# A change to a kernel

A Trainium2 kernel in raw Bass. Each change is traced through the code before it is run; then its result is given, and at the end why.

## The inputs

From the reference program:

~~~python
D_MODEL = 1024
BATCH = 1
SEQ = 512
DEPTH = 2
DEC_BATCH = 8
DEC_SEQ = 16
PAST_LEN = 512
CHUNK = 64
N_MIXERS = 2
N_A_LAYERS = (DEPTH + 1) // 2
N_B_LAYERS = DEPTH // 2
A_HEADS = 16
A_HEAD_DIM = D_MODEL // A_HEADS
A_WIDTH = A_HEADS * A_HEAD_DIM
A_PAST_CHUNKS = 8
A_PAST = A_PAST_CHUNKS * CHUNK
A_BAND = A_PAST + CHUNK
REL_CLIP = 128
B_HEADS = 16
B_KV_HEADS = 4
B_HEAD_DIM = D_MODEL // B_HEADS
B_GROUP = B_HEADS // B_KV_HEADS
IDX_HEADS = 8
IDX_DIM = 64
TOPK_MAX = 256
B_QBLOCK = 64
B_Q = B_HEADS * B_HEAD_DIM
B_KV = B_KV_HEADS * B_HEAD_DIM
B_QI = IDX_HEADS * IDX_DIM
B_SPLITS = [B_Q, B_Q + B_KV, B_Q + 2 * B_KV, B_Q + 2 * B_KV + B_QI, B_Q + 2 * B_KV + B_QI + IDX_DIM]
B_IN = B_Q + 2 * B_KV + B_QI + IDX_DIM + IDX_HEADS
D_FF = 2816
ALPHA = (2.0 * DEPTH) ** 0.25
BETA = (8.0 * DEPTH) ** -0.25
LN_EPS = 1e-5
kernel_name = 'hybrid_streaming_encoder_step'
_drawn_inputs = setup_inputs
def setup_inputs(seed: int = 0) -> dict:
    key = jax.random.key(seed)
    ks = jax.random.split(key, 20)
    f32 = jnp.float32
    n_a_cache = min(A_PAST, PAST_LEN)
    def nrm(k, shape, scale):
        return jax.random.normal(k, shape, f32) * scale
    a_w_in = nrm(ks[8], (N_A_LAYERS, D_MODEL, 3 * A_WIDTH), D_MODEL ** -0.5)
    a_w_in = a_w_in.at[..., 2 * A_WIDTH:].multiply(BETA)
    b_w_in = nrm(ks[11], (N_B_LAYERS, D_MODEL, B_IN), D_MODEL ** -0.5)
    b_w_in = b_w_in.at[..., B_Q + B_KV:B_Q + 2 * B_KV].multiply(BETA)
    return {
        'x_prompt': nrm(ks[0], (BATCH, SEQ, D_MODEL), 1.0),
        'x_sample': nrm(ks[1], (DEC_BATCH, DEC_SEQ, D_MODEL), 1.0),
        'cache_a_k': nrm(ks[2], (N_A_LAYERS, DEC_BATCH, n_a_cache, A_HEADS, A_HEAD_DIM), 1.0),
        'cache_a_v': nrm(ks[3], (N_A_LAYERS, DEC_BATCH, n_a_cache, A_HEADS, A_HEAD_DIM), BETA),
        'cache_b_k': nrm(ks[4], (N_B_LAYERS, DEC_BATCH, PAST_LEN, B_KV_HEADS, B_HEAD_DIM), 1.0),
        'cache_b_v': nrm(ks[5], (N_B_LAYERS, DEC_BATCH, PAST_LEN, B_KV_HEADS, B_HEAD_DIM), BETA),
        'cache_b_idx': nrm(ks[6], (N_B_LAYERS, DEC_BATCH, PAST_LEN, IDX_DIM), 1.0),
        'ln_g': 1.0 + nrm(ks[7], (DEPTH, 3, D_MODEL), 0.02),
        'ln_b': nrm(ks[13], (DEPTH, 3, D_MODEL), 0.02),
        'ffn_w_gate': nrm(ks[14], (DEPTH, 2, D_MODEL, D_FF), D_MODEL ** -0.5),
        'ffn_w_up': nrm(ks[15], (DEPTH, 2, D_MODEL, D_FF), D_MODEL ** -0.5),
        'ffn_w_down': nrm(ks[16], (DEPTH, 2, D_FF, D_MODEL), BETA * D_FF ** -0.5),
        'a_w_in': a_w_in,
        'a_rel_bias': nrm(ks[9], (N_A_LAYERS, A_HEADS, 2 * REL_CLIP + 1), 0.5),
        'a_w_out': nrm(ks[10], (N_A_LAYERS, A_WIDTH, D_MODEL), BETA * A_WIDTH ** -0.5),
        'b_w_in': b_w_in,
        'b_w_out': nrm(ks[12], (N_B_LAYERS, B_Q, D_MODEL), BETA * B_Q ** -0.5),
    }
def setup_inputs(seed=0):
    import zlib
    import numpy as np
    out = dict(_drawn_inputs(seed))
    spreads = {}
    factors = {'cache_a_k': 3.735, 'cache_a_v': 2.944, 'a_rel_bias': 4.789}
    for name, (base, spread) in spreads.items():
        noise = np.random.default_rng([zlib.crc32(name.encode()), seed]).standard_normal(out[name].shape)
        drawn = base * np.exp(spread * noise) if base else spread * noise
        out[name] = __import__('jax').numpy.asarray(drawn.astype(out[name].dtype))
    for name, factor in factors.items():
        out[name] = (out[name] * factor).astype(out[name].dtype)
    return out
~~~

## The kernel

This version passes the check below. Parts that the changes do not touch are left out, as marked.

~~~python
from contextlib import ExitStack
import concourse.bass as bass
from concourse import mybir
from concourse.alu_op_type import AluOpType as ALU
ACT = mybir.ActivationFunctionType
F32 = mybir.dt.float32
F32R = mybir.dt.float32r
ds = bass.ds
P = 128
BIG = 1e30
TAKEN = -3e38
def row(t, i):
# ... lines 13 to 15 left out
def hybrid_encoder_step(nc, io):
    SEQ, D = io["x_prompt"].shape[1:]
    NB, NT = io["x_sample"].shape[:2]
    F = io["ffn_w_gate"].shape[3]
    PAST = io["cache_a_k"].shape[2]
    H, DH = io["cache_a_k"].shape[3:]
    KV = io["cache_b_k"].shape[3]
    IH = io["b_w_in"].shape[2] - D - 2 * KV * DH
    IH = (IH - DH) // (DH + 1)
    CLIP = (io["a_rel_bias"].shape[2] - 1) // 2
    KD = D // P
    QT = SEQ // P
    TT = QT + NB * NT // P
    T = TT * P
    TH = T // 2
# ... lines 31 to 46 left out
    NORM_OF = [0, 2, 3, 5]
# ... lines 48 to 53 left out
    SETS = DP // 2 + 1
    KH = KD // 2
    RING = 7
    FIRST = (0, 5, 3, 1, 2, 4, 6)
    X_OF = (0, 3, 4, 2, 5, 1, 6)
# ... lines 59 to 63 left out
    NSUM = KD - 2
# ... lines 65 to 67 left out
    def op_pair(kind, dp, j):
        if dp == 0:
            return 2 * FIRST.index(j) + kind
        at = ((0, RING + KD), (2 * RING + KD, 3 * RING + KD))[(dp - 1) % 2][kind]
        return 2 * RING + CYCLE * ((dp - 1) // 2) + at + j
    def op_down(g, d):
        return 2 * RING + CYCLE * g + (RING if g < SETS - 1 else 0) + d
    def load_pair(kind, dp):
        if dp == 0:
            return kind
        at = ((0, 1 + KH), (2 + KH, 3 + KH))[(dp - 1) % 2][kind]
        return 2 + (4 + KH) * ((dp - 1) // 2) + at
# ... lines 80 to 97 left out
    with ExitStack() as ctx:
        def sb(name, shape, dt=F32, c=ctx):
            return c.enter_context(nc.sbuf_tensor(name, shape, dt))
        def sem(name):
            return ctx.enter_context(nc.semaphore(name))
        def sems(name):
            return [sem(f"{name}{s}") for s in range(2)]
        xres = sb("xres", [P, KD, T])
        raw2 = sb("raw2", [P, 2, KD * 2 * P])
        wh4 = sb("wh4", [P, 4, KH * P], F32R)
        wl4 = sb("wl4", [P, 4, KH * P], F32R)
        raw = [raw2[:, s, 0:KD * P].rearrange("p (k c) -> p k c", c=P) for s in range(2)]
        wh, wl = ([w[:, 2 * s:2 * s + 2, :].rearrange("p a (k c) -> p (a k) c", c=P) for s in range(2)] for w in (wh4, wl4))
        ident = sb("ident", [P, P])
        one = sb("one", [P, P])
        eps = sb("eps", [P, 1])
        g_t = sb("g_t", [P, 6 * KD])
        b_t = sb("b_t", [P, 6 * KD])
        nat = sb("nat", [P, 2, T])
        big = sb("big", [P, 8, T])
        mx = sb("mx", [P, 2])
# ... lines 119 to 126 stand in the diff
        prob = [big[:, 2, :], big[:, 3, :]]
        prob_t = sq
        v_new = [big[:, 5, :], big[:, 4, :]]
        xnat = big[:, :, :].rearrange("p a n -> p (a n)").rearrange("p (j d) -> p j d", d=D)
        def quarters(i):
            return big[:, i:i + 2, :].rearrange("p a (c n) -> p (a c) n", c=2)
        c_buf = [quarters(2), quarters(0)]
        sil, hf = quarters(4), quarters(6)
        front = big[:, 0:4, :].rearrange("p a n -> p (a n)")
        back = big[:, 6:8, :].rearrange("p a n -> p (a n)")
        spare = nat[:, :, :].rearrange("p a n -> p (a n)")
        at_mx, at_sum, at_inv = (sb(n, [P, 4, 2]) for n in ("at_mx", "at_sum", "at_inv"))
        same_t = sb("same_t", [P, P])
        rep = sb("rep", [8, P])
        nslope = sb("nslope", [P, H])
        nslope_s = sb("nslope_s", [P, 2])
        nsl8 = sb("nsl8", [8, 2])
        frame = sb("frame", [P, 1])
        top8 = sb("top8", [P, 4, 8])
        R0 = 88064
        def layout(name, first, second, fill=True, third=()):
            with ExitStack() as c:
                got = [sb(n, s, d, c) for n, s, d in first]
                used = 0
                for n, s, d in first:
# ... lines 152 to 156 left out
                if not fill:
                    return got + [sb(n, s, d, c) for n, s, d in third]
                if used < R0:
                    sb(f"{name}_pad", [P, (R0 - used) // 4], F32, c)
                return got + [sb(n, s, d, c) for n, s, d in second]
# ... lines 162 to 169 left out
        xh, xl = layout("std", [("std_gap", [P, R0 // 4], F32)], [("xh", [P, KD, T], F32R), ("xl", [P, KD, T], F32R)])[1:]
        (a_qT, a_kT, a_v, a_kc_t, a_toep, a_bias_s, a_qb, a_kc, a_vc, a_pt) = layout(
            "a", [("a_qT", [P, KD, T], F32), ("a_kT", [P, KD, T], F32), ("a_v", [P, TT, D], F32),
                  ("a_kc_t", [P, 2, 4, NK], F32), ("a_toep", [P, 2, SEQ], F32),
                  ("a_bias_s", [P, 2, NK], F32), ("a_qb", [P, 2, P], F32)],
            [("a_kc", [P, 2, KT_, D // 2], F32), ("a_vc", [P, 2, KT_, D // 2], F32), ("a_pt", [P, 4, SEQ], F32)])
        (b_qT, b_kT, b_v, qiT, kiT, w_nat, dist, seen, b_mask_s, work, ki_c, ki_ct, lw, qib,
         b_kdup, b_kc_t, b_qb, b_kc, b_vc, b_pt) = layout(
            "b", [("b_qT", [P, KD, T], F32), ("b_kT", [P, 2, T], F32), ("b_v", [P, TT, KV * DH], F32),
                  ("qiT", [P, 4, T], F32), ("kiT", [P, T], F32), ("w_nat", [P, TT, IH], F32),
# ... lines 180 to 184 left out
        ps = ctx.enter_context(nc.psum_tensor("ps", [P, 8, 512], F32))
# ... lines 186 to 190 left out
        w_lo = sems("w_lo")
        mm_done = sems("mm_done")
        out_taken = sems("out_taken")
        f_raw = sems("f_raw")
        f_hi, f_lo, f_s, f_mm = (sem(n) for n in ("f_hi", "f_lo", "f_s", "f_mm"))
        f_snap, f_c11, f_c12, f_c22, f_c21 = (sem(n) for n in ("f_snap", "f_c11", "f_c12", "f_c22", "f_c21"))
        silu_done, h_done, h_hi, h_lo = (sem(n) for n in ("silu_done", "h_done", "h_hi", "h_lo"))
        f_dn, f_c12a = sem("f_dn"), sem("f_c12a")
        t_done, th_ready, tl_ready = (sem(n) for n in ("t_done", "th_ready", "tl_ready"))
        x_in = sems("x_in")
        ln_in = sem("ln_in")
        s_const = sem("s_const")
        zsum_done = sem("zsum_done")
# ... lines 204 to 210 stand in the diff
        rstd_done = sem("rstd_done")
        centred = sem("centred")
        scaled = sem("scaled")
        x_ready = sem("x_ready")
        xh_ready = sem("xh_ready")
        xl_ready = sem("xl_ready")
        s_ln = sem("s_ln")
        y_turned = sem("y_turned")
        y_copied = sem("y_copied")
        x_turned = sem("x_turned")
        nat_stored = sems("nat_stored")
        v_stored = sem("v_stored")
        nat_turned = sems("nat_turned")
# ... lines 224 to 322 left out
        def x_res(k):
            return xres[:, k, 0:TH] if k < KH else two(xres[:, k, :])
# ... lines 325 to 340 left out
        spread_ps = [flat[:, 2048:2048 + T], flat[:, 3072:3072 + T]]
# ... lines 342 to 368 left out
        def pipelined(e, lags, body, peel=0):
# ... lines 370 to 373 left out
            first = max((max(lags) + 1) // 2 * 2, peel)
            for t in range(first):
                step(t, t % 2, lambda d: t // 2 + d, lambda lag: t >= lag)
            with e.Fori(first // 2, NB) as b:
# ... lines 378 to 383 left out
        def _(sp):
            sp.dma_start(lnraw[:, 0, :], io["ln_g"].rearrange("l j (k p) -> (l j k) p", p=P)).then_inc(ln_in, 16)
            sp.dma_start(lnraw[:, 1, :], io["ln_b"].rearrange("l j (k p) -> (l j k) p", p=P)).then_inc(ln_in, 16)
            for half in range(2):
                c = slice(D // 2 * half, D // 2 * (half + 1))
                sp.dma_start(xnat[:, 0:TT - 1, c], io["x_prompt"].rearrange("o (j p) d -> p (o j) d", p=P)[:, :, c]).then_inc(x_in[half], 16)
                sp.dma_start(xnat[:, TT - 1, c], io["x_sample"].rearrange("b t d -> (b t) d")[:, c]).then_inc(x_in[half], 16)
# ... lines 391 to 402 left out
            def store_rows(i):
                r = STEP * i
                sp.dma_start(bass.AP(tensor=skewed.tensor, offset=r * (L_EXT + P + 1),
                                     ap=[[P * (L_EXT + P), H], [L_EXT + P + 1, STEP], [1, L_EXT]]),
                             tab[0:H, :].unsqueeze(1).to_broadcast([H, STEP, L_EXT])).then_inc(tab_stored, 16)
            def ffn(f, skip=0):
# ... lines 409 to 425 left out
                def down_step(g, d):
                    load = load_down(g, d)
                    first, tiles = set_tiles(g)
                    if d % 2 == 0:
                        space(load)
                        sp.dma_start(raw2[:, load % 2, 0:tiles * 2 * P].rearrange("p (k c) -> p k c", c=2 * P),
                                     wd[:, first:first + tiles, P * d:P * (d + 2)]).then_inc(f_raw[load % 2], 16)
# ... lines 433 to 448 left out
            def cached(m):
# ... lines 450 to 453 left out
                def unit(b, s, k):
                    waits = not isinstance(b, int) or b > 0
                    if k == 0:
                        if waits:
                            for bank in {kx_bank(m, s, p) for p in range(mix["pairs"])}:
                                p, ago = (2 + bank, 4) if m == 0 else (0, 1)
                                sp.wait_ge(kx_done[bank], kx_index(m, b, s, p) + (1 - ago))
# ... lines 461 to 475 left out
                def first():
# ... lines 477 to 481 left out
                return first, others
# ... lines 483 to 507 left out
            first, others = cached(0)
# ... lines 509 to 517 left out
            first()
# ... lines 519 to 525 left out
            q0, k0, v0, i0 = 0, D, D + KV * DH, D + 2 * KV * DH
# ... lines 527 to 559 left out
            first, others = cached(1)
            first()
# ... lines 562 to 565 left out
            for k in range(KD):
                sp.wait_ge(y_copied, k + 1)
                c = slice(P * k, P * (k + 1))
                store_tile(k % 2, P, io["y_prompt"][0, :, c].rearrange("(j p) c -> p j c", p=P),
                           io["y_sample"][:, :, c].rearrange("b t c -> (b t) c"))
            for s in range(2):
                sp.wait_ge(nat_stored[s], 32 * ([6, 5][s] + KD // 2))
        @block.gpsimd
        def _(pool):
            for s in range(2):
                pool.sem_inc(w_lo[s], 1)
            for s in (pnorm_done, pnorm_done):
                pool.sem_inc(s, 1)
# ... lines 579 to 585 stand in the diff
                pool.wait_ge(w_hi[s], n + 1)
                nc.gpsimd.tensor_tensor(wl[s][:, 0:kt, :], raw[s][:, 0:kt, :], wh[s][:, 0:kt, :].bitcast(F32),
                                        ALU.subtract).then_inc(w_lo[s], 1)
            def steps(base, count, kt, kt_next):
                if count > 1:
                    with pool.Fori(0, count - 1) as i:
                        for s in range(2):
                            split_low(s, i + (base + 1), kt)
                if kt_next:
                    for s in range(2):
                        split_low(s, base + count, kt_next)
            def x_low(base):
                for k in range(KD - 2):
                    pool.wait_ge(xh_ready, base + k + 1)
                    pool.wait_ge(x_ready, base + k + 1)
                    nc.gpsimd.tensor_tensor(xl[:, k, :], xres[:, k, :], xh[:, k, :].bitcast(F32),
                                            ALU.subtract).then_inc(xl_ready, 1)
            def x_low_blocks(base):
                for k in range(KD):
                    pool.wait_ge(xh_ready, base + k + 1)
                    pool.wait_ge(x_ready, base + k + 1)
                    nc.gpsimd.tensor_tensor(x_block(xbl, k), x_res(k), x_block(xbh, k).bitcast(F32),
                                            ALU.subtract).then_inc(xl_ready, 1)
# ... lines 609 to 632 left out
            def scale_probs(m, u):
# ... lines 634 to 636 left out
                for r in range(2):
                    pr = prob_buf(m, u, r)[:, 0:w]
                    nc.gpsimd.tensor_scalar(pr, pr, at_inv[:, u % 4, r:r + 1], 1.0, ALU.mult, ALU.mult).then_inc(at_normed, 1)
            def slope_bias(u):
# ... lines 641 to 644 left out
                for r in range(2):
                    h = 2 * t + r
                    nc.gpsimd.tensor_scalar(bias_buf(u, r)[:, 0:w], seen[:, off:off + w], nslope[:, h:h + 1], 1.0,
                                            ALU.mult, ALU.mult).then_inc(bias_ready, 1)
            def normalise(m):
                for u in range(UNITS_S):
# ... lines 651 to 655 left out
                    nc.gpsimd.tensor_scalar(pr, pr, rinv[:, u % 2:u % 2 + 1], 1.0, ALU.mult, ALU.mult).then_inc(pnorm_done, 1)
            def mask_bias(u, cg):
                pool.wait_ge(mask_loaded[u % 2], 16 * (u // 2 + 1))
                pool.wait_ge(score_done, cg + 1)
                nc.gpsimd.tensor_scalar(nat[:, u % 2, 0:NK], b_mask_s[:, u % 2, :], nslope_s[:, u % 2:u % 2 + 1], 1.0,
                                        ALU.mult, ALU.mult).then_inc(bias_ready, 1)
# ... lines 662 to 701 left out
                if u + 2 < NU:
                    slope_bias(u + 2)
            normalise(1)
            steps(b_out, B_OUT, KD, None)
            x_low_blocks(5 * KD)
        @block.scalar
        def _(act):
            def split_high(s, n, kt):
                act.wait_ge(raw_loaded[s], n * 16 + 16)
                act.wait_ge(mm_done[s], n + 1)
                nc.scalar.activation(wh[s][:, 0:kt, :], raw[s][:, 0:kt, :], ACT.Copy).then_inc(w_hi[s], 1)
            def square_of(n, d, norm):
                act.wait_ge(out_taken[d % 2], n + 2)
# ... lines 715 to 720 stand in the diff
                        d = 2 * i + s
                        if i < DOWN - 1:
                            split_high(s, base + i + 1, KD)
                        elif s == 0:
                            high(f, 0)
                        else:
                            for q in range(1, 5):
                                high(f, q)
                        square_of(base + i, d, norm)
                for q in range(5, RING):
                    high(f, q)
            def high(f, q):
                a, x, j = operand[q]
# ... lines 734 to 754 left out
            def ffn(f, finish):
# ... lines 756 to 788 left out
                def late_h(q):
                    a, dp, j = operand[q]
                    if a == 1 and j == 6:
                        high_h(f, dp)
                def down_step(g, d):
                    q = op_down(g, d)
                    act.wait_ge(f_mm, OPS * f + q + 1)
                    if q + RING < OPS:
                        high(f, q + RING)
                    if g == SETS - 1:
                        L = NORM_OF[f]
                        act.wait_ge(f_dn, KD * (SETS * f + g) + d + 1)
                        act.wait_ge(h_lo, DP * (f + 1))
# ... lines 802 to 807 stand in the diff
                def finish(d):
                    if d >= KD - 2:
                        s = d - (KD - 2)
                        act.wait_ge(f_mm, OPS * f + OPS - 1 + s)
                        split_high(s, n, KD)
                return finish
            def to_ffn(f):
                def finish(d):
                    for q in {3: (0,), 4: (1,), 5: (2,), 6: (3, 4), 7: (5, 6)}.get(d, ()):
# ... lines 817 to 826 stand in the diff
                    if split:
                        src = sq[:, k % 2, 0:TH] if k < KH else two(sq[:, k % 2, :])
                        nc.scalar.activation(x_block(xbh, k), src, ACT.Identity, scale=g, bias=b).then_inc(xh_ready, 1)
                    elif not last:
                        nc.scalar.activation(xh[:, k, :], sq[:, k % 2, :], ACT.Identity, scale=g, bias=b).then_inc(xh_ready, 1)
                    nc.scalar.activation(xres[:, k, :], sq[:, k % 2, :], ACT.Identity, scale=g, bias=b).then_inc(x_ready, 1)
                    if last and k >= 1:
                        y_out(k - 1)
                if last:
                    y_out(KD - 1)
            def y_out(k):
                act.wait_ge(y_turned, k + 1)
                act.wait_ge(nat_stored[k % 2], 32 * ([6, 5][k % 2] + k // 2))
# ... lines 840 to 854 left out
            def exps(cg, s, w):
# ... lines 856 to 858 left out
                nc.scalar.activation(prob[s][:, 0:w], score[s][:, 0:w], ACT.Exp, bias=mx[:, s:s + 1], scale=-1.0,
                                     accum_out=rsum[:, s:s + 1]).then_inc(exp_done, 1)
            def prompt(m):
                for u in range(NU + 4):
                    if u < NU:
                        U, w = m * NU + u, P * (u % QT + 1)
                        for r in range(2):
# ... lines 866 to 869 left out
                            nc.scalar.activation(pr, pr, ACT.Exp, bias=at_mx[:, u % 4, r:r + 1], scale=-1.0,
# ... lines 871 to 916 left out
            for k in range(KD):
# ... lines 918 to 923 left out
                nc.scalar.activation(xres[:, k, :], src, ACT.Copy).then_inc(x_ready, 1)
# ... lines 925 to 978 left out
        def _(dve):
            def slopes():
                dve.wait_ge(const_b, 19 + H)
                for s in range(2):
                    if s:
                        dve.wait_ge(slope_mm, 1)
                    nc.vector.tensor_tensor_reduce(out=top8[0:8, s, :], in0=ident[0:8, 0:8], in1=nslope[0:8, 8 * s:8 * s + 8],
                                                   scale=1.0, scalar=0.0, op0=ALU.mult, op1=ALU.add,
                                                   accum_out=nsl8[:, s:s + 1]).then_inc(slope_mm, 1)
                dve.wait_ge(slope_mm, 3)
                nc.vector.tensor_copy(nslope_s[:], ps[:, 5, 0:2]).then_inc(s_const, 1)
            def add_stats(L, d, taken, count):
                if d < KD - 1:
                    dve.wait_ge(taken, count)
                    if d:
                        if d > 1:
                            dve.wait_ge(zsum_done, NSUM * L + d - 1)
                        nc.vector.tensor_tensor(zsum, xres[:, 0, :] if d == 1 else zsum, xres[:, d, :],
                                                ALU.add).then_inc(zsum_done, 1)
                        dve.wait_ge(sq_done, L * KD + d + 1)
                        if d > 1:
                            dve.wait_ge(qsum_done, NSUM * L + d - 1)
                        nc.vector.tensor_tensor(qsum, sq[:, 0, :] if d == 1 else qsum, sq[:, d % 2, :],
                                                ALU.add).then_inc(qsum_done, 1)
            def down(base, norm, f):
                for i in range(DOWN):
                    for s in range(2):
                        d, z = 2 * i + s, xres[:, 2 * i + s, :]
                        if i == DOWN - 1:
                            sums(f, s, 0)
# ... lines 1009 to 1012 left out
                        nc.vector.scalar_tensor_tensor(out=two(z), in0=two(z), scalar=ALPHA, in1=out2(s),
                                                       op0=ALU.mult, op1=ALU.add).then_inc(out_taken[s], 1)
                        add_stats(norm, d, out_taken[s], base + i + 2)
            def sums(f, kind, dp):
                load = load_pair(kind, dp)
                n = 4 * (2 * DP * f + pair_no(kind, dp))
                a11, a21, a12, a22 = (quarter_of(load, h, c) for h, c in ((0, 0), (0, 1), (1, 0), (1, 1)))
                s1, s2, s3, s4 = (sum_of(kind, dp, i) for i in range(4))
                dve.wait_ge(f_raw[load % 2], raw_count(f, load))
                if f or dp:
                    dve.wait_ge(f_lo, OPS * f + op_pair(kind, dp, 0) - 2)
                nc.vector.tensor_tensor(s1, a21, a22, ALU.add).then_inc(f_s, 1)
                nc.vector.tensor_tensor(s3, a11, a21, ALU.subtract).then_inc(f_s, 1)
                dve.wait_ge(f_s, n + 1)
                nc.vector.tensor_tensor(s2, s1, a11, ALU.subtract).then_inc(f_s, 1)
                dve.wait_ge(f_s, n + 3)
                nc.vector.tensor_tensor(s4, a12, s2, ALU.subtract).then_inc(f_s, 1)
            def low(f, q):
                dve.wait_ge(f_hi, OPS * f + q + 1)
                k = tiles_of(q)
                nc.vector.tensor_tensor(low_of(q)[:, 0:k, :], weights_of(q), high_of(q)[:, 0:k, :].bitcast(F32),
                                        ALU.subtract).then_inc(f_lo, 1)
            def diff(f, base, i):
                lo, hi = xres[:, 0:KH, :], xres[:, KH:KD, :]
# ... lines 1037 to 1041 left out
                nc.vector.tensor_tensor(tt[:, i, :, :], x, y, ALU.subtract).then_inc(t_done, 1)
            def low_diff(f, i):
                dve.wait_ge(th_ready, 4 * f + i + 1)
                nc.vector.tensor_tensor(xbl[:, 3 + i, :, :], tt[:, i, :, :], xbh[:, 3 + i, :, :].bitcast(F32),
                                        ALU.subtract).then_inc(tl_ready, 1)
            def ffn(f, base):
                def pair_step(kind, dp, j):
# ... lines 1049 to 1063 left out
                    if j == 6 and kind:
# ... lines 1065 to 1071 left out
                        nc.vector.scalar_tensor_tensor(out=hf, in0=sil, scalar=0.5, in1=c, op0=ALU.mult,
                                                       op1=ALU.mult).then_inc(h_done, 1)
# ... lines 1074 to 1082 left out
                def next_operand(q):
                    if q + RING < OPS:
                        a, x, j = operand[q + RING]
                        if a < 2 and x and j == 0:
                            sums(f, a, x)
                        low(f, q + RING)
                def low_h(dp):
                    dve.wait_ge(h_hi, DP * f + dp + 1)
                    nc.vector.tensor_tensor(h_tiles(hl, dp), hf, h_tiles(hh, dp).bitcast(F32), ALU.subtract).then_inc(h_lo, 1)
# ... lines 1092 to 1095 left out
                def down_step(g, d):
                    q = op_down(g, d)
                    z, L, n = xres[:, d, :], NORM_OF[f], KD * (SETS * f + g) + d
                    b = down_bank(d)
                    dve.wait_ge(f_mm, OPS * f + q + 1)
                    nc.vector.scalar_tensor_tensor(out=two(z), in0=two(z), scalar=ALPHA if g == 0 else 1.0,
                                                   in1=ps[:, b:b + 2, 0:TH], op0=ALU.mult, op1=ALU.add).then_inc(f_dn, 1)
                    next_operand(q)
                    if g == SETS - 1:
                        add_stats(L, d, f_dn, n + 1)
                        if f == 1 and d in (1, 2):
                            sums(f + 1, d - 1, 0)
                        if f == 1:
                            for q in {4: (0,), 5: (1, 2), 6: (3, 4)}.get(d, ()):
                                low(f + 1, q)
                diff(f, base, 0)
                ffn_order(pair_step, down_step)
            def norm(L, last=False, split=None):
                def centre(k):
                    nc.vector.tensor_tensor(xres[:, k, :], xres[:, k, :], spread_ps[0], ALU.subtract).then_inc(centred, 1)
# ... lines 1116 to 1130 stand in the diff
                    dve.wait_ge(centred, L * KD + k + 1)
                    if k >= 2:
                        dve.wait_ge(x_ready, (L + 1) * KD + k - 1)
                    nc.vector.tensor_tensor(sq[:, k % 2, :], xres[:, k, :], spread_ps[1], ALU.mult).then_inc(scaled, 1)
                if last or split:
                    return
                base = (L + 1) * KD
                dve.wait_ge(xl_ready, base + KD - 2)
                for k in range(KD - 2, KD):
                    dve.wait_ge(xh_ready, base + k + 1)
                    dve.wait_ge(x_ready, base + k + 1)
                    nc.vector.tensor_tensor(xl[:, k, :], xres[:, k, :], xh[:, k, :].bitcast(F32), ALU.subtract).then_inc(xl_ready, 1)
            def keys(m, n, i, t, stores):
# ... lines 1144 to 1154 left out
            def bias_scores(cg, s, w, scores, bias, out=None):
# ... lines 1156 to 1158 left out
                nc.vector.tensor_tensor_reduce(out=(score[s] if out is None else out)[:, 0:w], in0=scores, in1=bias,
                                               scale=-1.0, scalar=3e38, op0=ALU.add, op1=ALU.min, accum_out=mx[:, s:s + 1]).then_inc(score_done, 1)
            def bias_pair(m, u):
                U, t, qt = m * NU + u, u // QT, u % QT
                w = P * (qt + 1)
                for r in range(2):
                    if m == 0:
                        if qt == 0:
                            dve.wait_ge(bias_ready, 2 * t + r + 1)
                        bias = toep_buf(t, r)[:, SEQ - w:SEQ]
                    else:
                        dve.wait_ge(bias_ready, H + 2 * u + r + 1)
                        bias = bias_buf(u, r)[:, 0:w]
# ... lines 1172 to 1174 left out
                    nc.vector.tensor_tensor_reduce(out=prob_buf(m, u, r)[:, 0:w], in0=ps[:, 2 * (u % 2) + r, 0:w], in1=bias,
                                                   scale=-1.0, scalar=3e38, op0=ALU.add, op1=ALU.min,
                                                   accum_out=at_mx[:, u % 4, r:r + 1]).then_inc(at_biased, 1)
            def invert_sums(m, u):
# ... lines 1179 to 1182 left out
                nc.vector.reciprocal(at_inv[:, u % 4, :], at_sum[:, u % 4, :]).then_inc(at_inverted, 1)
# ... lines 1184 to 1192 left out
            def attention(m):
# ... lines 1194 to 1208 left out
                def unit(b, s, k):
# ... lines 1210 to 1230 left out
                    elif k == 2:
# ... lines 1232 to 1236 left out
                        nc.vector.reciprocal(rinv[:, s:s + 1], rsum[:, s:s + 1]).then_inc(rinv_done, 1)
# ... lines 1238 to 1252 left out
                for k in range(KD):
                    nc.vector.tensor_copy(xh[:, k, :], mix["qT"][:, k, :]).then_inc(oh_ready, 1)
                    dve.wait_ge(oh_ready, m * KD + k + 1)
                    nc.vector.tensor_tensor(xl[:, k, :], mix["qT"][:, k, :], xh[:, k, :].bitcast(F32),
                                            ALU.subtract).then_inc(ol_ready, 1)
            def selection():
                dve.wait_ge(dist_done, 4)
                nc.vector.scalar_tensor_tensor(out=dist[:], in0=dist[:], scalar=-1.0, in1=dist[:], op0=ALU.mult,
                                               op1=ALU.max).then_inc(cut_done, 1)
                nc.vector.tensor_tensor_reduce(out=qib_scratch, in0=same_t[:, 0:NT], in1=b_mask_s[:, 1, 0:NT], scale=1.0,
                                               scalar=0.0, op0=ALU.mult, op1=ALU.add, accum_out=frame[:]).then_inc(cut_done, 1)
# ... lines 1264 to 1267 left out
                nc.vector.scalar_tensor_tensor(out=b_mask_s[:, 0, :], in0=b_mask_s[:, 0, :], scalar=-1.0,
                                               in1=b_mask_s[:, 0, :], op0=ALU.mult, op1=ALU.max).then_inc(cut_done, 1)
# ... lines 1270 to 1280 left out
                nc.vector.tensor_tensor(lw[:].rearrange("p (b x) -> p b x", x=P + NT)[:, :, 0:NT],
                                        ps[:, 2, 0:P].rearrange("p (b x) -> p b x", x=NT),
                                        same_t[:].rearrange("p (b x) -> p b x", x=NT), ALU.mult).then_inc(lw_ready, 1)
# ... lines 1284 to 1293 left out
                for i in range(3 * IH):
# ... lines 1295 to 1300 left out
                    if h == 0:
                        nc.vector.tensor_scalar(wk, score[i % 2][:, 0:w], w_nat[:, q, 0:1], None, ALU.mult).then_inc(ix_acc, 1)
                    else:
                        dve.wait_ge(ix_acc, i)
                        nc.vector.scalar_tensor_tensor(out=wk, in0=score[i % 2][:, 0:w], scalar=w_nat[:, q, h:h + 1],
                                                       in1=wk, op0=ALU.mult, op1=ALU.add).then_inc(ix_acc, 1)
# ... lines 1307 to 1336 left out
                for x in range(4):
                    nc.vector.tensor_scalar(outs[x], tiles[x], TAKEN / 2, BIG, ALU.is_gt, ALU.mult).then_inc(seen_done, 1)
# ... lines 1339 to 1348 left out
            sums(0, 0, 0)
            sums(0, 1, 0)
# ... lines 1351 to 1355 left out
            nc.vector.tensor_copy(tab[0:H, 0:NK - CLIP], rb[:, 0:1].to_broadcast([H, NK - CLIP])).then_inc(tab_built, 1)
            dve.wait_ge(s_ln, 1)
            nc.vector.tensor_copy(g_t[:], ps[:, 4, 0:6 * KD]).then_inc(s_const, 1)
            nc.vector.tensor_copy(b_t[:], ps[:, 4, 64:64 + 6 * KD]).then_inc(s_const, 1)
# ... lines 1360 to 1376 left out
            for s in range(2):
                dve.wait_ge(w_hi[s], b_out + 1)
                nc.vector.tensor_tensor(wl[s][:, 0:KD, :], raw[s][:, 0:KD, :], wh[s][:, 0:KD, :].bitcast(F32),
                                        ALU.subtract).then_inc(w_lo[s], 1)
# ... lines 1381 to 1389 left out
        def _(pe):
            def unit(s, n, kt, xa, xb):
                pe.wait_ge(w_lo[s], n + 2)
                pe.wait_ge(out_taken[s], n + 1)
                for k in range(kt):
                    for j, (w, x) in enumerate(((wh[s], xa), (wh[s], xb), (wl[s], xa))):
                        for c in range(2):
                            mm = nc.tensor.matmul(ps[:, 2 * s + c, 0:TH], w[:, k, :], x[:, k, TH * c:TH * (c + 1)],
                                                  start=k == 0 and j == 0, stop=k == kt - 1 and j == 2)
                mm.then_inc(mm_done[s], 1)
            def first_pair(n, high, low, base):
                def products(s, parts, k, last=False):
                    for w, x in parts:
                        for c in range(2):
                            mm = nc.tensor.matmul(ps[:, 2 * s + c, 0:TH], w[:, k, :], x[:, k, TH * c:TH * (c + 1)],
                                                  start=k == 0 and w is wh[s] and x is xh, stop=last and x is xl)
                    if last:
                        mm.then_inc(mm_done[s], 1)
# ... lines 1408 to 1419 left out
            def pairs(base, first, count, kt, xa, xb):
                if count > first:
                    with pe.Fori(first, count) as i:
                        for s in range(2):
                            unit(s, i + base, kt, xa, xb)
            def ffn(f, base):
                def pair_step(kind, dp, j):
                    q, no = op_pair(kind, dp, j), 2 * DP * f + pair_no(kind, dp)
                    bank, x = 3 * kind + (0, 1, 0, 1, 0, 2, 0)[j], X_OF[j]
                    if dp == 0 and j == 3:
                        bank = 6 + kind
# ... lines 1431 to 1445 left out
                    if dp == 0 and j in (0, 5):
                        k0 = base + (KH if j == 5 else 0)
                        for k in range(KH):
                            pe.wait_ge(xh_ready, k0 + k + 1)
                            for w in (wh_, wl_):
                                nc.tensor.matmul(ps[:, bank, 0:TH], w[:, k, :], xbh[:, x, k, :], start=k == 0 and w is wh_,
                                                 stop=False)
                        for k in range(KH):
                            pe.wait_ge(xl_ready, k0 + k + 1)
                            mm = nc.tensor.matmul(ps[:, bank, 0:TH], wh_[:, k, :], xbl[:, x, k, :], start=False,
                                                  stop=k == KH - 1)
                    else:
                        for k in range(KH):
                            for i, (w, xb) in enumerate(((wh_, xbh), (wh_, xbl), (wl_, xbh))):
                                mm = nc.tensor.matmul(ps[:, bank, 0:TH], w[:, k, :], xb[:, x, k, :],
                                                      start=starts and k == 0 and i == 0, stop=k == KH - 1 and i == 2,
                                                      skip_group_check=not starts)
                    mm.then_inc(f_mm, 1)
                def down_products(g, d, first, last, tiles):
                    q, b = op_down(g, d), down_bank(d)
                    wh_, wl_ = high_of(q), low_of(q)
                    for k in range(first, last):
                        for i, (w, x) in enumerate(((wh_, hh), (wh_, hl), (wl_, hh))):
                            for c in range(2):
                                mm = nc.tensor.matmul(ps[:, b + c, 0:TH], w[:, k, :], x[:, k, TH * c:TH * (c + 1)],
                                                      start=k == 0 and i == 0, stop=k == tiles - 1 and i == 2)
                    return mm
# ... lines 1473 to 1490 left out
                        if d == 1:
                            pe.wait_ge(h_lo, DP * (f + 1))
                            for e in range(2):
                                down_products(g, e, 2, tiles, tiles).then_inc(f_mm, 1)
                        return
                    down_waits(g, d)
                    if d == 0:
                        pe.wait_ge(h_lo, DP * f + 2 * g + 1)
                    down_products(g, d, 0, tiles, tiles).then_inc(f_mm, 1)
                ffn_order(pair_step, down_step)
            def statistics(L, taken, count):
                def sums(i, of, first):
# ... lines 1503 to 1516 stand in the diff
                    pe.wait_ge(nat_taken[s], t + 1)
                    if before and s:
                        before()
                    r = rows[s]
                    for j in range(TT):
                        o = 2048 + 1024 * s + P * j
                        mm = nc.tensor.transpose(flat[:, o:o + r], stage[s][0:r, P * j:P * (j + 1)], ident[0:r, 0:r])
                    mm.then_inc(nat_turned[s], 1)
            def attention(m):
                mix = MIX[m]
                def scores(u):
                    U, t, qt = m * NU + u, u // QT, u % QT
# ... lines 1529 to 1535 left out
                def turn_probs(u):
                    U, qt = m * NU + u, u % QT
                    for r in range(2):
# ... lines 1539 to 1541 left out
                        for k in range(qt + 1):
                            mm = nc.tensor.transpose(ps[:, 4 + r, P * k:P * (k + 1)],
                                                     prob_buf(m, u, r)[:, P * k:P * (k + 1)], ident[:])
                        mm.then_inc(at_turned, 1)
                def outputs(u):
# ... lines 1547 to 1551 left out
                    for k in range(qt + 1):
                        for r in range(2):
                            col = DH * (2 * t + r) if m == 0 else DH * (t // 2)
                            mm = nc.tensor.matmul(ps[DH * r:DH * (r + 1), 6 + t % 2, P * qt:P * (qt + 1)],
                                                  mix["v"][:, k, col:col + DH], mix["pt"][:, 2 * (u % 2) + r, P * k:P * (k + 1)],
                                                  start=k == 0, stop=k == qt)
                    mm.then_inc(at_summed, 1)
# ... lines 1559 to 1572 left out
                M = P // n_pairs
                def stream(b, s, k):
                    cg = b * 2 + (m * UNITS + s)
                    if k == 0:
                        pe.wait_ge(k_loaded[s], b * 16 + 16 * (m * NB + 1))
                        for p in range(n_pairs):
                            bank = kx_bank(m, s, p)
                            pe.wait_ge(kx_taken[bank], kx_index(m, b, s, p) + 1)
                            for q in range(KT_):
                                mm = nc.tensor.transpose(ps[:, 6 + bank, P * q:P * (q + 1)],
                                                         mix["kc"][:, s, q, P * p:P * (p + 1)], ident[:])
                            mm.then_inc(kx_done[bank], 1)
                    elif k == 1:
                        pe.wait_ge(o_copied, b * 2 + (m * UNITS_S + s + 1))
                        nc.tensor.transpose(ps[:, 4 + s, P:2 * P], o_nat(m, s), ident[:]).then_inc(o_turned, 1)
                    elif k == 2:
                        for bank in {kx_bank(m, s, p) for p in range(n_pairs)}:
                            p = n_pairs - 2 + bank if m == 0 else 0
                            pe.wait_ge(kx_taken[bank], kx_index(m, b, s, p) + 2)
                        pe.wait_ge(qb_ready, b * 2 + (m * UNITS_S + s + 1))
                        pe.wait_ge(score_done, cg + 2)
                        for lo, hi in ((0, PAST), (PAST, NK)):
                            for p in range(n_pairs):
                                mm = nc.tensor.matmul(flat[M * p:M * (p + 1), lo:hi], mix["qb"][:, s, M * p:M * (p + 1)],
                                                      mix["kc_t"][:, s, p, lo:hi], start=True, stop=True)
                        mm.then_inc(s_done, 1)
                    elif k == 3:
# ... lines 1600 to 1602 left out
                        for q in range(KT_):
                            nc.tensor.transpose(ps[:, 2 + s, P * q:P * (q + 1)], prob[s][:, P * q:P * (q + 1)], ident[:])
                        nc.tensor.transpose(ps[0:NT, 4 + s, 256:256 + P], prob[s][:, PAST:NK], ident[:]).then_inc(prob_turned, 1)
                    else:
# ... lines 1607 to 1614 left out
                        for p in range(n_pairs):
                            mm = nc.tensor.matmul(ps[M * p:M * (p + 1), 4 + s, 0:P],
                                                  prob_t[0:NT, s, PAST + M * p:PAST + M * (p + 1)],
                                                  v_new[s][0:NT, P * p:P * (p + 1)], start=False, stop=True)
                        mm.then_inc(o_done, 1)
# ... lines 1620 to 1623 left out
            def indexer():
# ... lines 1625 to 1631 left out
                def sum_heads(b):
                    pe.wait_ge(is_relu, b + 1)
                    for lo, hi in ((0, PAST), (PAST, NK)):
                        mm = nc.tensor.matmul(flat[:, 3072 + lo:3072 + hi], lw[:, P * b:P * (b + 1)],
                                              relu_s[b % 2][:, lo:hi], start=b == 0, stop=b == NB - 1)
                    mm.then_inc(ws_mm, 1)
# ... lines 1638 to 1642 left out
                for b in range(NB):
                    pe.wait_ge(ki_loaded[b % 2], 16 * (b // 2 + 1))
                    for q in range(KT_):
                        mm = nc.tensor.transpose(ps[0:DH, b % 2, P * q:P * (q + 1)], ki_c[:, b % 2, q, :], ident[:])
                    mm.then_inc(ki_turned, 1)
                    for i in range(each * b, each * (b + 1)):
                        prompt(i)
                    pe.wait_ge(ki_ready, b + 1)
                    pe.wait_ge(qib_ready, b + 1)
                    if b >= 1:
                        pe.wait_ge(is_relu, b)
                    nc.tensor.matmul(dots_s[:, 0:PAST], qib[:, b % 2, :], ki_ct[:, b % 2, :], start=True, stop=True)
                    nc.tensor.matmul(dots_s[:, PAST:NK], qib[:, b % 2, :],
                                     kiT[0:DH, SEQ + NT * b:SEQ + NT * (b + 1)], start=True, stop=True).then_inc(is_mm, 1)
                    if b >= 1:
                        sum_heads(b - 1)
                sum_heads(NB - 1)
# ... lines 1660 to 1666 stand in the diff
                if k % (KD // 2) == 0:
                    pe.wait_ge(x_in[k // (KD // 2)], 32)
                if k >= 2:
                    pe.wait_ge(x_ready, k - 1)
                for j in range(TT):
                    o = 1024 * (k % 2) + P * j
                    mm = nc.tensor.transpose(flat[:, o:o + P], xnat[:, j, P * k:P * (k + 1)], ident[:])
                mm.then_inc(x_turned, 1)
            pe.wait_ge(x_ready, KD)
            ffn(0, 0)
            statistics(0, f_dn, KD * SETS)
            first_pair(a_in, xh_ready, xl_ready, KD)
# ... lines 1679 to 1685 stand in the diff
                turn(i + (a_in + A_Q), i)
            attention(0)
            project_out(a_out, 0)
            statistics(1, out_taken[1], a_out + DOWN + 1)
            ffn(1, 2 * KD)
            statistics(2, f_dn, 2 * KD * SETS)
            ffn(2, 3 * KD)
            statistics(3, f_dn, 3 * KD * SETS)
            first_pair(b_in, xh_ready, xl_ready, 4 * KD)
            for i in (1, 2):
                for s in range(2):
                    unit(s, b_in + i, KD, xh, xl)
            turn(b_in + 2, A_K + A_V, (DH, IH), weights_by_row)
# ... lines 1699 to 1709 left out
            for k in range(KD):
# ... lines 1711 to 1713 left out
                for j in range(TT):
                    o = 1024 * (k % 2) + P * j
                    mm = nc.tensor.transpose(flat[:, o:o + P], xres[:, k, P * j:P * (j + 1)], ident[:])
                mm.then_inc(y_turned, 1)
# ... lines 1718 to 1722 left out
def kernel(**inputs):
# ... lines 1724 to 1729 left out
    for name, a in inputs.items():
# ... lines 1731 to 1734 left out
        io[name] = nc.dram_tensor(f"in_{name}", a.shape, _mybir.dt.from_np(a.dtype), kind="ExternalInput").ap()
    for name, shape in _OUTS:
        io[name] = nc.dram_tensor(f"out_{name}", shape, _mybir.dt.float32, kind="ExternalOutput").ap()
# ... lines 1738 to 1740 left out
~~~

## The check

Each version is built for the chip and then run in the instruction-level simulator with its race detector on. The run must end, and the outputs must be finite and agree with the reference within bounds. A version can fail by a data race, a semaphore race, a deadlock, NaN or inf, wrong values, a read of memory that it has not written, or a refusal by the build. The simulator fills memory that was never written with NaN and refuses most reads of bytes that still belong to an earlier tile. The race detector takes semaphore waits and drains, with what follows from them, as order. Queue order serves between TensorE's matmuls and transposes, except in the row-tile case below; on another engine it does not order a compute instruction's write after an earlier compute instruction's read, whatever the distance. It also counts as data races, when nothing orders them, two engines on one PSUM bank and 32-partition quadrant, reads included; two matmuls from different row tiles of one tiling mode into one bank and quadrant; and two Pool instructions in which different Q7 cores both read or both write the same 16 partitions, the cores being counted from each operand's start partition. A wait on an engine's compute instruction covers its earlier compute instructions. Most reads of SBUF or PSUM bytes last written under another tensor's name are refused, padding included.

## Change 1, to the kernel above

~~~diff
--- before.py
+++ after.py
@@ -119,8 +119,8 @@
         rsum = sb("rsum", [P, 2])
         rinv = sb("rinv", [P, 2])
         zsum, qsum = big[:, 0, :], big[:, 1, :]
-        m2, var = big[:, 2, :], big[:, 3, :]
-        std = m2
+        mean_c, m2, var, std, rstd = (sb(n, [P, TT]) for n in ("mean_c", "m2", "var", "std", "rstd"))
+        ones, ready = sb("ones", [P, 1]), sb("ready", [P, 1])
         sq = big[:, 6:8, :]
         stage = [big[:, 4, :], big[:, 5, :]]
         score = [big[:, 0, :], big[:, 1, :]]
@@ -204,7 +204,7 @@
         sq_done = sem("sq_done")
         qsum_done = sem("qsum_done")
         mean_done = sem("mean_done")
-        msq_done = sem("msq_done")
+        cols_done, mc_done, spread = sem("cols_done"), sem("mc_done"), sem("spread")
         m2_done = sem("m2_done")
         var_done = sem("var_done")
         std_done = sem("std_done")
@@ -579,7 +579,8 @@
             nc.gpsimd.memset(ident[:], 0.0).then_inc(s_const, 1)
             nc.gpsimd.memset(eps[:], EPS).then_inc(s_const, 1)
             nc.gpsimd.memset(one[:], 1.0 / D).then_inc(s_const, 1)
-            pool.wait_ge(s_const, 3)
+            nc.gpsimd.memset(ones[:], 1.0 / D).then_inc(s_const, 1)
+            pool.wait_ge(s_const, 4)
             nc.gpsimd.affine_select(out=ident[:], in_=ident[:], compare_op=ALU.not_equal, fill=1.0, base=0,
                                     pattern=[[-1, P]], channel_multiplier=1).then_inc(s_const, 1)
             def split_low(s, n, kt):
@@ -715,6 +716,10 @@
                 if d >= 2:
                     act.wait_ge(qsum_done, NSUM * norm + max(d - 2, 1))
                 nc.scalar.activation(sq[:, d % 2, :], xres[:, d, :], ACT.Square).then_inc(sq_done, 1)
+                if d == KD - 2:
+                    load_root()
+            def load_root():
+                nc.scalar.activation(ready[:], eps[:], ACT.Sqrt)
             def down(base, norm, f):
                 for i in range(DOWN):
                     for s in range(2):
@@ -802,6 +807,8 @@
                         if d >= 2:
                             act.wait_ge(qsum_done, NSUM * L + max(d - 2, 1))
                         nc.scalar.activation(sq[:, d % 2, :], xres[:, d, :], ACT.Square).then_inc(sq_done, 1)
+                        if d == KD - 2:
+                            load_root()
                         finish(d)
                 ffn_order(pair_step, down_step)
             def to_project(f, n):
@@ -817,10 +824,8 @@
                         high(f, q)
                 return finish
             def norm(L, last=False, split=False):
-                act.wait_ge(mean_done, L + 1)
-                nc.scalar.activation(m2, spread_ps[0], ACT.Square).then_inc(m2_done, 1)
                 act.wait_ge(var_done, L + 1)
-                nc.scalar.activation(std, var, ACT.Sqrt, bias=eps[:, 0:1]).then_inc(std_done, 1)
+                nc.scalar.activation(std[:], var[:], ACT.Sqrt, bias=eps[:, 0:1]).then_inc(std_done, 1)
                 for k in range(KD):
                     act.wait_ge(scaled, L * KD + k + 1)
                     g, b = (t[:, L * KD + k:L * KD + k + 1] for t in (g_t, b_t))
@@ -1116,15 +1121,19 @@
                 if split:
                     low(split, 5)
                     low(split, 6)
+                dve.wait_ge(cols_done, 2 * L + 1)
+                nc.vector.tensor_copy(mean_c[:], ps[:, 7, 0:TT]).then_inc(mc_done, 1)
+                dve.wait_ge(mc_done, L + 1)
+                nc.vector.tensor_tensor(m2[:], mean_c[:], mean_c[:], ALU.mult).then_inc(m2_done, 1)
                 dve.wait_ge(m2_done, L + 1)
-                centre(0)
-                dve.wait_ge(msq_done, L + 1)
-                nc.vector.tensor_tensor(var, spread_ps[1], m2, ALU.subtract).then_inc(var_done, 1)
-                for k in range(1, 3):
+                dve.wait_ge(cols_done, 2 * L + 2)
+                nc.vector.tensor_tensor(var[:], ps[:, 6, 0:TT], m2[:], ALU.subtract).then_inc(var_done, 1)
+                dve.wait_ge(std_done, L + 1)
+                nc.vector.reciprocal(rstd[:], std[:]).then_inc(rstd_done, 1)
+                dve.wait_ge(mean_done, L + 1)
+                for k in range(3):
                     centre(k)
-                dve.wait_ge(std_done, L + 1)
-                nc.vector.reciprocal(spread_ps[1], std).then_inc(rstd_done, 1)
-                dve.wait_ge(rstd_done, L + 1)
+                dve.wait_ge(spread, L + 1)
                 for k in range(KD):
                     if k + 3 < KD:
                         centre(k + 3)
@@ -1503,14 +1512,26 @@
                     for lo, hi in ((0, 512), (512, T)):
                         mm = nc.tensor.matmul(spread_ps[i][:, lo:hi], one[:], of[:, lo:hi], start=first, stop=not first)
                     return mm
+                def columns(bank, of, first):
+                    for j in range(TT):
+                        mm = nc.tensor.matmul(ps[:, bank, j:j + 1], of[:, P * j:P * (j + 1)], ones[:, 0:1],
+                                              start=first and j == 0, stop=not first and j == TT - 1)
+                    return mm
                 pe.wait_ge(zsum_done, NSUM * (L + 1))
+                columns(7, zsum, True)
+                pe.wait_ge(qsum_done, NSUM * (L + 1))
+                columns(6, qsum, True)
+                pe.wait_ge(taken, count)
+                columns(7, xres[:, KD - 1, :], False).then_inc(cols_done, 1)
+                pe.wait_ge(sq_done, KD * (L + 1))
+                columns(6, sq[:, 1, :], False).then_inc(cols_done, 1)
                 sums(0, zsum, True)
-                pe.wait_ge(qsum_done, NSUM * (L + 1))
-                sums(1, qsum, True)
-                pe.wait_ge(taken, count)
                 sums(0, xres[:, KD - 1, :], False).then_inc(mean_done, 1)
-                pe.wait_ge(sq_done, KD * (L + 1))
-                sums(1, sq[:, 1, :], False).then_inc(msq_done, 1)
+                pe.wait_ge(rstd_done, L + 1)
+                for j in range(TT):
+                    mm = nc.tensor.matmul(spread_ps[1][:, P * j:P * (j + 1)], rstd[:, j:j + 1].to_broadcast([P, P]), ident[:],
+                                          start=True, stop=True)
+                mm.then_inc(spread, 1)
             def turn(n, t, rows=(P, P), before=None):
                 for s in range(2):
                     pe.wait_ge(out_taken[s], n + 2)
@@ -1660,7 +1681,7 @@
             def weights_by_row():
                 nc.tensor.matmul(ps[:, 2, 0:P], rep[:], stage[1][0:IH, SEQ:T], start=True, stop=True).then_inc(lw_mm, 1)
             pe.wait_ge(ln_in, 32)
-            pe.wait_ge(s_const, 4)
+            pe.wait_ge(s_const, 5)
             nc.tensor.transpose(ps[:, 4, 0:6 * KD], lnraw[:, 0, :], ident[0:6 * KD, 0:6 * KD])
             nc.tensor.transpose(ps[:, 4, 64:64 + 6 * KD], lnraw[:, 1, :], ident[0:6 * KD, 0:6 * KD]).then_inc(s_ln, 1)
             for k in range(KD):
@@ -1679,7 +1700,7 @@
             pairs(a_in, 1, A_Q, KD, xh, xl)
             pe.wait_ge(slope_mm, 2)
             nc.tensor.matmul(ps[:, 5, 0:2], rep[:], nsl8[:], start=True, stop=True).then_inc(slope_mm, 1)
-            pe.wait_ge(s_const, 7)
+            pe.wait_ge(s_const, 8)
             with pe.Fori(0, A_K + A_V) as i:
                 for s in range(2):
                     unit(s, i + (a_in + A_Q), KD, xh, xl)
~~~

### Trace

1. Hunks in order.
- Buffers: `m2`, `var` and `std` stop being slices of `big` and become [P, 5] tensors. `mean_c`, `rstd`, `ones` and `ready` are new.
- Semaphores: `msq_done` goes; `cols_done`, `mc_done` and `spread` arrive.
- Pool: one more memset on `s_const`; its wait goes 3 to 4.
- ACT: a `load_root` Sqrt of `eps` into `ready` after the square of d=6, in both `square_of` and the FFN `down_step`. The mean square leaves ACT; std shrinks to [P, 5].
- DVE: copy of bank 7, square, variance from bank 6, reciprocal, then three `centre` calls and a wait on `spread`.
- PE: `columns` into banks 7 and 6, `sums(0)` later, then a broadcast of `rstd` into `spread_ps[1]`.
- PE `s_const` waits go 4 to 5 and 7 to 8.

2. Sizes. SEQ=512 plus 128 sample rows gives T=640, TT=5, KD=8, NSUM=6. `spread_ps[0]` is flat 2048:2688, banks 4 and 5. `spread_ps[1]` is 3072:3712, all of bank 6 and columns 0:128 of bank 7.

3. `s_const`. Four memsets give 4, then the pool passes `wait_ge(s_const, 4)` and `affine_select` gives 5. The g_t and b_t copies need `s_ln`, which PE raises only after waiting for 5, so they cannot fill that count. The slopes copy waits `slope_mm` 3, whose last increment also comes from PE after that wait. The total is 5+3=8, matching the later wait. `ones` and `ident` are therefore written before PE reads either. No other `s_const` wait is printed; the left-out lines are not guessed at.

4. Space. Printed permanent tensors: xres 20480, raw2 16384, wh4 and wl4 16384, ident and one 1024, g_t and b_t 384, nat 5120, big 20480: 80256. same_t and rep add 1024. The small ones, each rounded up to 32 bytes, add 512: 81792. The std layout is 88064+40960=129024. The sum is 210816 of about 208 KiB. The a layout has first part 61440+16896+4096+4224+1024=87680, padded to 88064, and second part 16384+16384+8192=40960, the same total. Seven new tensors at 32 bytes are 224, giving 211040, with about 1,800 left. No further permanent tensor is printed, so the total fits on what is shown.

5. What do the column matmuls compute? Stationary is `of[:, P*j:P*(j+1)]`, moving is `ones[:, 0:1]`. Output m is the sum over partitions of of[k, 128j+m]/1024, token 128j+m's mean contribution, in column j. All operands are fp32 in SBUF with K=128, M=128, N=1, and the output is fp32 PSUM in one bank. This is legal by the Trainium skill's TensorE and PSUM pages.

6. Do five column matmuls share a bank correctly? For bank 7, j=0 has start=True and clears the bits of the bank's four quadrants. Then j=1..4 have start=False, find clear bits and overwrite. The second call has no start, so all five columns add, and j=4 stops. The Trainium skill's PSUM page gives this idiom: first_mm only on the first matmul in the bank, disjoint columns. A start on every j would also have cleared bits of earlier columns; `start=first and j == 0` avoids that. Banks 6 and 7 interleave their groups, but each is a separate zero region. `sums(0)` touches only 4 and 5.

7. Are the inputs complete? For L=0, `zsum_done` 6 covers adds d=1..6, holding xres 0..6. `qsum_done` 6 covers squares 0..6. `taken` at KD*SETS covers d=7's last update, and `sq_done` 8 covers sq[:, 1]. For L=1 the count a_out+DOWN+1 matches the last `out_taken[1]` update. L=2 uses 12, 2*KD*SETS and 24. The counts agree.

8. Bank 7 is now written after the zsum wait, earlier than the qsum wait. Can DVE still read banks 6 or 7? The old `sums(1, qsum, True)` already wrote both before `taken`, and at qsum 6 the d=7 read had not been waited for, so an ordered d=7 read lies elsewhere. Reads for d=0..6 precede the d=6 zsum add on DVE, which the new wait covers. The DVE work between the zsum and qsum adds is only an SBUF add. ACT squares and weight splits read SBUF. In project_out the outputs use banks 0..3. That `down_bank` is left out does not reopen this: the earlier reads sit under the zsum increment.

9. Reads against PE's next writes. DVE copies bank 7 after `cols_done` 2L+1 while PE may write bank 6: different banks. DVE reads bank 6 after 2L+2 while PE writes 4 and 5. PE returns to 6 and 7 only after `rstd_done` L+1, and both DVE reads precede that reciprocal. No same-bank overlap remains. The variance op has one PSUM input and one SBUF input, which is allowed.

10. DVE chain. The copy is followed by `wait_ge(mc_done, L + 1)`, the square by the `m2_done` wait; variance to ACT goes through `var_done`, std back through `std_done`, the reciprocal to PE through `rstd_done`. Every read after a write has a semaphore. `m2_done` now comes from DVE once per norm, so L+1 is still its value.

11. Reuse in the next norm. `mean_c` was read by the square, which was waited for. `m2` was read by variance, covered through ACT's `std_done`. `var` was read by std, also covered by `std_done`. ACT overwrites `std` after a later `var_done`, which covers the earlier reciprocal. `rstd` was read by PE, and DVE waited `spread`. `ready` is written repeatedly by ACT without an increment: is that unordered? After `load_root`, std increments `std_done`, DVE waits it and later raises `scaled`, which ACT waits before reaching the next `load_root`. Ordered. Nothing reads `ready`; `eps` was set long before, through PE's transposes and ACT's wait for them.

12. Broadcast. Stationary element [k, m] is rstd[k, j] and moving is `ident`, so out[m, n] = rstd[n, j], placed at columns 128j+n: the order `scaled` needs. j=0..3 fill bank 6, and j=4 fills bank 7 columns 0:128. Each has start and stop, and a start clears bits, not data, so earlier blocks survive. The step-0 stationary pattern keeps partitions in dim 0; the Trainium skill states no bar on it for fp32. The earlier column groups were stopped.

13. Does `centre` overwrite anything in use? It runs after `mean_done` L+1, the last PE read of xres[:, 7] and zsum. ACT's squares are covered because PE waited `sq_done` before issuing those sums. `sq` is overwritten after `spread`, later than PE's read of sq[:, 1]. Removing the large `m2` and `var` only frees big[2:4]. `centre` reads banks 4 and 5 while PE writes 6 and 7.

14. Circular waits? PE: both columns, `mean_done`, then wait rstd. DVE: cols 1 and 2, var, wait std, reciprocal, wait mean, wait spread. ACT needs only var. Each wait's producer is earlier in its queue than anything depending on it. The split-norm `low` calls depend on ACT's `f_hi`, issued before its var wait.

15. Values. The variance is still mean of squares minus squared mean in fp32, with `eps` in std, and 1/std reaches `scaled` unchanged.

16. Weighing. No fault follows from the printed lines. The riskiest new access is the column write to banks 6 and 7 with one start per bank, followed by their reuse for `rstd`; `pe.wait_ge(rstd_done, L + 1)` and `start=first and j == 0` close it. Residual doubt lies in left-out `s_const` waits and the builder's view of the step-0 stationary operand. The forecast is a pass.

Verdict before the run: it passes the check (chance of passing: 82 in 100).

### Result

The version passed the check. It also gave the right result on a Trainium2 chip.

## Why change 1 passed

A near version failed with a data race:

~~~text
PsumBankConflict: PSUM bank conflict (core 0): DVE READ(ps) and the earlier PE WRITE(ps) both use PSUM bank 7, partitions 0-31, and nothing orders them: the earlier instruction is PE instruction #2966 and engine DVE is only synchronized with PE instructions through #2961.
Prior Instruction I-17564 :  PE Matmult out=[dt.float32@ps_set+3596:[[4096, 128], [1, 1]]] in=[dt.float32@ones_set:[[1, 128], [1, 1]], dt.float32@big_set+4992:[[5120, 128], [1, 128]]] start_tensor_calc=False stop_tensor_calc=True tile_size=(128, 128) tile_position=(0, 0)  update:S[cols_done]++1
[cut]
~~~

From that version to this one:

~~~diff
--- before.py
+++ after.py
@@ -1128,5 +1128,5 @@
                 dve.wait_ge(m2_done, L + 1)
                 dve.wait_ge(cols_done, 2 * L + 2)
-                nc.vector.tensor_tensor(var[:], ps[:, 7, 8:8 + TT], m2[:], ALU.subtract).then_inc(var_done, 1)
+                nc.vector.tensor_tensor(var[:], ps[:, 6, 0:TT], m2[:], ALU.subtract).then_inc(var_done, 1)
                 dve.wait_ge(std_done, L + 1)
                 nc.vector.reciprocal(rstd[:], std[:]).then_inc(rstd_done, 1)
@@ -1513,18 +1513,17 @@
                         mm = nc.tensor.matmul(spread_ps[i][:, lo:hi], one[:], of[:, lo:hi], start=first, stop=not first)
                     return mm
-                def columns(at, of, first):
+                def columns(bank, of, first):
                     for j in range(TT):
-                        mm = nc.tensor.matmul(ps[:, 7, at + j:at + j + 1], of[:, P * j:P * (j + 1)], ones[:, 0:1],
-                                              start=first and at == 0 and j == 0, stop=not first and at == 8 and j == TT - 1,
-                                              skip_group_check=True)
+                        mm = nc.tensor.matmul(ps[:, bank, j:j + 1], of[:, P * j:P * (j + 1)], ones[:, 0:1],
+                                              start=first and j == 0, stop=not first and j == TT - 1)
                     return mm
                 pe.wait_ge(zsum_done, NSUM * (L + 1))
-                columns(0, zsum, True)
+                columns(7, zsum, True)
                 pe.wait_ge(qsum_done, NSUM * (L + 1))
-                columns(8, qsum, True)
+                columns(6, qsum, True)
                 pe.wait_ge(taken, count)
-                columns(0, xres[:, KD - 1, :], False).then_inc(cols_done, 1)
+                columns(7, xres[:, KD - 1, :], False).then_inc(cols_done, 1)
                 pe.wait_ge(sq_done, KD * (L + 1))
-                columns(8, sq[:, 1, :], False).then_inc(cols_done, 1)
+                columns(6, sq[:, 1, :], False).then_inc(cols_done, 1)
                 sums(0, zsum, True)
                 sums(0, xres[:, KD - 1, :], False).then_inc(mean_done, 1)
~~~

The easiest place to break is the pair of column sums that PE writes and DVE reads. In this version the means sit in bank 7 and the mean squares in bank 6. DVE's `tensor_copy(mean_c[:], ps[:, 7, 0:TT])` waits only for `cols_done` 2L+1, while PE may still be issuing the second `columns(6, sq[:, 1, :], False)`. The two touch different banks. DVE reads bank 6 only after `dve.wait_ge(cols_done, 2 * L + 2)`, and PE returns to banks 6 and 7 only after `pe.wait_ge(rstd_done, L + 1)`.

The near version kept both sums in bank 7, the squares at column 8 on. Its message names a DVE read of `ps` and PE instruction #2966, a matmul at `ps_set+3596`, which is bank 7 (3584) plus column 12, the last of the second group, carrying `cols_done`. DVE was synchronised only through #2961, five matmuls earlier: the end of the first group. The DVE instruction is not named; it is likely the `mean_c` copy, which waited only for that first increment. Disjoint columns do not help: the Trainium skill's PSUM page, like the message, counts bank and 32-partition quadrant, not address.

One start per bank, `start=first and j == 0`, keeps the five columns accumulating.

The trace in hindsight. The forecast was right. Step 9 decided it: "different banks" for the `mean_c` copy against PE's second group, then the `rstd_done` wait before PE returns to 6 and 7. Step 6 rightly closed the start flags.
Step 8 is weak, not shown false: "an ordered d=7 read lies elsewhere" is inferred from the old code, and `down_bank` is left out, so the early bank 7 write rested partly on unseen lines. Step 7 has one wrong number: for L=2 the wait is `NSUM * (L + 1)` = 6*3 = 18, not 12. The code uses the formula, so the conclusion that the counts agree stands. Step 4 assumed 32-byte rounding and that no further permanent tensor exists; step 3 left unseen `s_const` waits open.
The pass settles space, the counts and the early write for the simulator, and the build accepts the step-0 stationary operand. The chip run adds a right result there, which alone does not prove the ordering.

To carry over. When two PSUM sums get separate semaphore counts so that a reader can start on the first, check that they lie in different banks (or quadrants): disjoint columns of one bank still conflict while TensorE writes the second.
